# A change to a kernel

A Trainium2 kernel in Tile. Each change is traced through the code before it is run; then its result is given, and at the end why.

## The inputs

From the reference program:

~~~python
D_MODEL = 1024
BATCH = 1
SEQ = 1024
DEPTH = 1
RET_HEADS = 4
RET_HEAD_DIM = 128
RET_WIDTH = RET_HEADS * RET_HEAD_DIM
RET_CHUNK = 128
ROPE_BASE = 10000.0
SGU_GROUPS = 4
SGU_GROUP_DIM = 128
SGU_WIDTH = SGU_GROUPS * SGU_GROUP_DIM
SGU_CHUNK = 128
MIX_WIDTH = RET_WIDTH + SGU_WIDTH
PROJ_WIDTH = 4 * RET_WIDTH + 2 * SGU_WIDTH
D_FF = 2816
CONV_WIDTH = 3
EPS = 1e-6
kernel_name = "hymba_style_retention_sgu_convffn"
_first_inputs = setup_inputs
_narrow_inputs = setup_inputs
_drawn_inputs = setup_inputs
def setup_inputs(seed: int = 0) -> dict:
    key = jax.random.key(seed)
    ks = jax.random.split(key, 16)
    f32 = jnp.float32
    nrm = lambda k, shape, scale: jax.random.normal(k, shape, f32) * scale
    return {
        "x": nrm(ks[0], (BATCH, SEQ, D_MODEL), 1.0),
        "mix_norm_g": 1.0 + nrm(ks[1], (DEPTH, D_MODEL), 0.01),
        "w_in": nrm(ks[2], (DEPTH, D_MODEL, PROJ_WIDTH), D_MODEL ** -0.5),
        "ret_norm_g": 1.0 + nrm(ks[3], (DEPTH, RET_WIDTH), 0.01),
        "sgu_ln_g": 1.0 + nrm(ks[4], (DEPTH, SGU_GROUPS, SGU_GROUP_DIM), 0.01),
        "sgu_ln_b": nrm(ks[5], (DEPTH, SGU_GROUPS, SGU_GROUP_DIM), 0.01),
        "sgu_w_s": nrm(ks[6], (DEPTH, SGU_GROUPS, SGU_CHUNK, SGU_CHUNK), SGU_CHUNK ** -0.5),
        "sgu_b_s": 1.0 + nrm(ks[7], (DEPTH, SGU_GROUPS, SGU_CHUNK), 0.01),
        "w_out": nrm(ks[8], (DEPTH, MIX_WIDTH, D_MODEL), MIX_WIDTH ** -0.5),
        "ffn_norm_g": 1.0 + nrm(ks[9], (DEPTH, D_MODEL), 0.01),
        "w_up": nrm(ks[10], (DEPTH, D_MODEL, 2 * D_FF), D_MODEL ** -0.5),
        "conv_w": nrm(ks[11], (DEPTH, CONV_WIDTH, 2 * D_FF), CONV_WIDTH ** -0.5),
        "conv_b": nrm(ks[12], (DEPTH, 2 * D_FF), 0.01),
        "w_down": nrm(ks[13], (DEPTH, D_FF, D_MODEL), D_FF ** -0.5),
        "final_norm_g": 1.0 + nrm(ks[14], (D_MODEL,), 0.01),
    }
def setup_inputs(seed=0):
    import zlib
    import numpy as np
    out = dict(_first_inputs(seed))
    spreads = {}
    factors = {'mix_norm_g': 5.241,
     'ret_norm_g': 8.0,
     'sgu_ln_g': 8.0,
     'sgu_ln_b': 8.0,
     'sgu_b_s': 8.0,
     'ffn_norm_g': 8.0,
     'conv_b': 8.0,
     'final_norm_g': 5.738}
    for name, (base, spread) in spreads.items():
        noise = np.random.default_rng([zlib.crc32(name.encode()), seed]).standard_normal(out[name].shape)
        drawn = base * np.exp(spread * noise) if base else spread * noise
        out[name] = __import__('jax').numpy.asarray(drawn.astype(out[name].dtype))
    for name, factor in factors.items():
        out[name] = (out[name] * factor).astype(out[name].dtype)
    return out
def setup_inputs(seed=0):
    out = dict(_narrow_inputs(seed))
    wider = {'ret_norm_g': 8.2,
     'sgu_ln_g': 11.4,
     'sgu_ln_b': 10.43,
     'sgu_b_s': 8.06,
     'ffn_norm_g': 5.55,
     'conv_b': 5.52,
     'final_norm_g': 6.42}
    for name, times in wider.items():
        mean = out[name].mean()
        out[name] = (mean + times * (out[name] - mean)).astype(out[name].dtype)
    return out
def setup_inputs(seed=0):
    import zlib
    import numpy as np
    out = dict(_drawn_inputs(seed))
    spreads = {}
    factors = {}
    for name, (base, spread) in spreads.items():
        noise = np.random.default_rng([zlib.crc32(name.encode()), seed]).standard_normal(out[name].shape)
        drawn = base * np.exp(spread * noise) if base else spread * noise
        out[name] = __import__('jax').numpy.asarray(drawn.astype(out[name].dtype))
    for name, factor in factors.items():
        out[name] = (out[name] * factor).astype(out[name].dtype)
    return out
~~~

## The kernel

This version passes the check below. Parts that the changes do not touch are left out, as marked.

~~~python
import math
from contextlib import ExitStack
import numpy as np
import concourse.bass as bass
import concourse.tile as tile
from concourse import mybir
from concourse._compat import with_exitstack
F32 = mybir.dt.float32
F32R = mybir.dt.float32r
AF = mybir.ActivationFunctionType
ALU = mybir.AluOpType
P = 128
D = 1024
S = 1024
KT = D // P
NCH = S // P
NH = 4
NG = 4
FF = 2816
FT = FF // P
HALF = 512
EPS = 1e-6
PAIR = (P, 2, HALF)
KH = FT // 2
NB = 4 * KH
def host_constants():
    f = np.float32
    half = P // 2
    inv = np.power(10000.0, -np.arange(half) / half).astype(f)
    ang = (np.arange(S, dtype=f)[:, None] * inv[None, :]).astype(f)
    cos, sin = np.cos(ang).astype(f), np.sin(ang).astype(f)
    cosT = np.concatenate([cos.T, cos.T], 0)
    sinT = np.concatenate([sin.T, -sin.T], 0)
    lg = np.log(f(1.0) - np.power(f(2.0), f(-5.0) - np.arange(NH, dtype=f))).astype(f)
    pos = np.arange(P, dtype=f)
    diff = pos[None, :] - pos[:, None]
    scale = f(P ** -0.5)
    dm = np.where(diff[None] >= 0, np.exp(lg[:, None, None] * np.maximum(diff, f(0))[None]), f(0)).astype(f)
    maskT = (dm * scale).transpose(1, 0, 2)
    kdec = (np.exp(lg[:, None] * (f(P) - f(1) - pos)[None]).astype(f) * scale).T
    qdec = np.exp(lg[:, None] * (pos + f(1))[None]).astype(f)
    cdec = np.exp(lg * f(P)).astype(f)
    tri = (pos[:, None] <= pos[None, :]).astype(f)
    return {
        "mq": np.ascontiguousarray(np.stack([maskT, np.broadcast_to(qdec[None], (P, NH, P))], 2).astype(f)),
        "rope": np.ascontiguousarray(np.stack([cosT, sinT], 1).astype(f)),
        "kdec": np.ascontiguousarray(kdec.astype(f)),
# ... lines 48 to 51 left out
HC = host_constants()
VEC = {"g1": (0, 8), "g2": (8, 8), "gf": (16, 8), "gr": (24, 4), "lng": (28, 4), "kdec": (32, 4), "cw": (36, 132), "cb": (168, 44)}
NVEC = 212
@with_exitstack
def decoder_layer(ctx, tc, io, out):
    nc = tc.nc
    cp = ctx.enter_context(tc.tile_pool(name="cp", bufs=1))
    up = ctx.enter_context(tc.tile_pool(name="up", bufs=38))
    hp = ctx.enter_context(tc.tile_pool(name="hp", bufs=4))
    wp = ctx.enter_context(tc.tile_pool(name="wp", bufs=3))
    sp = ctx.enter_context(tc.tile_pool(name="sp", bufs=2))
    pp = ctx.enter_context(tc.tile_pool(name="pp", bufs=4, space=bass.MemoryType.PSUM))
    dp = ctx.enter_context(tc.tile_pool(name="dp", bufs=1, space=bass.MemoryType.DRAM))
    def U(name, dt=F32, shape=(P, 1024)):
        return up.tile(list(shape), dt, tag="u", name=name)
    def H(name, shape=(P, 512)):
        return hp.tile(list(shape), F32, tag="h", name=name)
    def A(name):
        return pp.tile([P, HALF], F32, tag="acc", name=name, bufs=5)
    def M(name, shape=(P, 512)):
        return pp.tile(list(shape), F32, tag="sm", name=name, bufs=3)
    def W(name):
        return wp.tile([P, 8, P], F32, tag="w", name=name, bufs=4)
    vec = cp.tile([P, NVEC], F32, name="vec")
    ident = cp.tile([P, P], F32, name="ident")
    ones = cp.tile([P, P], F32, name="ones")
    tri = cp.tile([P, P], F32, name="tri")
    epst = cp.tile([P, 1], F32, name="epst")
    mhalf = cp.tile([P, 8], F32, name="mhalf")
    rc1 = cp.tile([P, 8], F32, name="rc1")
    def V(key, j=None):
        o, n = VEC[key]
        return vec[:, o:o + n] if j is None else vec[:, o + j:o + j + 1]
    hs = lambda t, h: t[:, h * HALF:(h + 1) * HALF]
    cut = lambda n: slice(n * P, (n + 1) * P)
    def split_w(src, name, tile=None, eng=None):
        n = src.shape[1]
        if tile:
            wh, wl = tile(name + "h"), tile(name + "l")
        else:
            wh = wp.tile([P, 8, P], F32R, tag="wh", name=name + "h")
            wl = wp.tile([P, 8, P], F32R, tag="wl", name=name + "l")
        nc.scalar.activation(wh[:, :n], src, AF.Copy)
        (eng or nc.vector).tensor_tensor(wl[:, :n], src, wh[:, :n].bitcast(F32), ALU.subtract)
        return wh, wl
    def split_dma(src, name):
        h, l = [wp.tile([P, 8, P], F32R, tag=f"w{x}", name=name + x) for x in "hl"]
        nc.gpsimd.dma_start(h, src)
        nc.scalar.activation(l, h.bitcast(F32), AF.Copy, scale=-1.0)
        nc.gpsimd.dma_start(l, src, accum_op=ALU.add)
        return h, l
    def load_w(src, name, n=KT, tile=None):
        w = W(name)
        nc.sync.dma_start(w[:, :n], src)
        return split_w(w[:, :n], name, tile)
    def split(src, name):
        h, l = U(name + "h", F32R, src.shape), U(name + "l", F32R, src.shape)
        nc.scalar.activation(h, src, AF.Copy)
        nc.vector.tensor_tensor(l, src, h.bitcast(F32), ALU.subtract)
        return h, l
    def mm(ps, w, r):
        wh, wl = w
        n = len(r)
        for k in range(n):
            rh, rl = r[k]
            for t, (a, b) in enumerate(((wh, rh), (wh, rl), (wl, rh))):
                a = a[k] if isinstance(a, list) else a[:, k]
                nc.tensor.matmul(ps, a, b, start=(k == 0 and t == 0), stop=(k == n - 1 and t == 2))
    def product(ps, w, r, start, part=None):
        wh, wl = w
        n = len(r)
        todo = [(wh, k, b) for k in range(n) for b in r[k]] + [(wl, k, r[k][0]) for k in range(n)]
        for i, (a, k, b) in list(enumerate(todo))[part or slice(None)]:
            nc.tensor.matmul(ps, a[:, k], b, start=(start and i == 0), stop=(i == 3 * n - 1), skip_group_check=not start)
    def UW(name):
        return U(name, F32, (P, 8, P))
    class Unit:
        def __init__(u, ws, R, name, tile=W, kh=4):
            u.wa, u.wb = ws
            u.kh = kh
            u.a = [u.wa[:, o:o + kh] for o in (0, kh)] if not isinstance(u.wa, list) else u.wa
            u.R, u.name, u.tile = R, name, tile
        def sub(u, o, a, b, op=ALU.subtract, eng=None):
            (eng or nc.vector).tensor_tensor(o, a, b, op)
        def prep(u, src, key, eng=None):
            h, l = split_w(src, u.name + key, eng=eng)
            return [(h[:, o:o + u.kh], l[:, o:o + u.kh]) for o in range(0, src.shape[1], u.kh)]
        def prep_a(u, eng=None):
            u.La = u.prep(u.wa, "a", eng)
        def sums_s(u, eng=None):
            k = u.kh
            u.s = s = u.tile(u.name + "s")[:, :2 * k]
            u.sub(s[:, :k], u.wb[:, :k], u.wb[:, k:], ALU.add, eng)
            u.sub(s[:, k:], s[:, :k], u.a[0], eng=eng)
        def split_s(u):
            u.Ls = u.prep(u.s, "b")
        def prep_s(u):
            u.sums_s()
            u.split_s()
        def sums_t(u, eng=None):
            k = u.kh
            u.t = t = u.tile(u.name + "t")[:, :2 * k]
            u.sub(t[:, k:], u.s[:, k:], u.a[1], eng=eng)
            u.sub(t[:, :k], u.a[0], u.wb[:, :k], eng=eng)
        def split_t(u):
            u.Lt = u.prep(u.t, "c")
        def prep_t(u):
            u.sums_t()
            u.split_t()
        def prep_b(u):
            u.Lb = u.prep(u.wb[:, u.kh:], "d")[0]
        def m1(u, bank=A):
            u.X = bank(u.name + "X")
            product(u.X, u.La[0], u.R["R11"], True)
        def n1(u):
            u.s1 = H(u.name + "p1")
            nc.scalar.activation(u.s1, u.X, AF.Copy)
        def m2(u):
            u.Z = A(u.name + "Z")
            product(u.Z, u.La[1], u.R["R21"], True)
        def n2(u):
            u.ra = U(u.name + "ra")
            u.sub(hs(u.ra, 0), u.Z, u.s1, ALU.add)
        def m5(u):
            u.Y = A(u.name + "Y")
            product(u.Y, u.Ls[0], u.R["T1"], True)
        def n5(u):
            u.s5 = H(u.name + "p5")
            nc.scalar.activation(u.s5, u.Y, AF.Copy, scale=-1.0)
        def m6(u):
            product(u.X, u.Ls[1], u.R["T2"], False)
        def n6(u):
            u.s6 = H(u.name + "p6")
            nc.scalar.activation(u.s6, u.X, AF.Copy)
        def m3(u):
            product(u.Y, u.Lt[1], u.R["R22"], False)
        def n3(u):
            u.sub(hs(u.ra, 1), u.s6, u.Y)
        def m7(u):
            product(u.X, u.Lt[0], u.R["T3"], False)
        def n7(u):
            u.rb = U(u.name + "rb")
            u.sub(hs(u.rb, 1), u.X, u.s5, ALU.add)
        def m4(u):
            product(u.X, u.Lb, u.R["T4"], False)
        def n4(u):
            nc.scalar.activation(hs(u.rb, 0), u.X, AF.Copy)
        def p(u, i, *k):
            getattr(u, f"m{i}")(*k)
            getattr(u, f"n{i}")()
    def load_pair(srcs, name, tile=W):
        ws = [tile(f"{name}w{j}")[:, :src.shape[1]] for j, src in enumerate(srcs)]
        for w, src in zip(ws, srcs):
            nc.sync.dma_start(w, src)
        return ws
    def finish(u):
        u.prep_s()
        u.p(5)
        u.p(6)
        u.prep_t()
        u.p(3)
        u.p(7)
        u.prep_b()
        u.p(4)
        return u.ra, u.rb
    def unit(srcs, R, name):
        u = Unit(load_pair(srcs, name), R, name)
        if name[0] == "u":
            h, l = split_dma(srcs[0], name + "a")
            u.La = [(h[:, o:o + 4], l[:, o:o + 4]) for o in (0, 4)]
        else:
            u.prep_a()
        u.p(1)
        u.p(2)
        return finish(u)
    def block(R, key, parts):
        R[key] = []
        for j, p in enumerate(parts):
            h, l = split(p, f"{key}{j}")
            R[key] += [(h[:, m], l[:, m]) for m in range(p.shape[1])]
    def sub2(eng, o, a, b):
        for j in range(2):
            eng.tensor_tensor(o[j], a[j], b[j], ALU.subtract)
    def both(us, *names):
        for n in names:
            for u in us:
                u.p(n) if isinstance(n, int) else getattr(u, n)()
    wk = [H(f"wk0{j}", (P, 4, P)) for j in range(2)]
    wq, wsv = W("wq0"), W("wsv0")
    wv, wg = UW("wv0"), UW("wg0")
    raw = [[U(f"x{half}{j}", F32, PAIR) for j in range(4)] for half in range(2)]
    r11, r21, r12, r22 = raw[0][:2], raw[0][2:], raw[1][:2], raw[1][2:]
    nc.vector.memset(ones, 1.0)
    nc.vector.memset(epst, EPS)
    nc.vector.memset(mhalf, -0.5)
    with tc.manual_schedule(engines={mybir.EngineType.SP}):
        def ldx(half, j):
            nc.sync.dma_start(raw[half][j], io["xT"][:, 2 * j:2 * j + 2, half * HALF:(half + 1) * HALF])
        nc.sync.dma_start(vec, io["vec"])
        nc.sync.dma_start(wk[0], io["w_in"][:, 4, :4])
        ldx(0, 0)
        ldx(0, 1)
        nc.sync.dma_start(wk[1], io["w_in"][:, 4, 4:])
        nc.sync.dma_start(wv, io["w_in"][:, 8])
        ldx(0, 2)
        ldx(0, 3)
        nc.sync.dma_start(wsv, io["w_in"][:, 20])
        ldx(1, 0)
        ldx(1, 1)
        nc.sync.dma_start(wq, io["w_in"][:, 0])
        ldx(1, 2)
        ldx(1, 3)
        nc.sync.dma_start(wg, io["w_in"][:, 12])
    R = {k: [] for k in ("R11", "R21", "T1", "T2", "R22", "T3", "T4")}
    def hi_lo(key, t, j=None):
        h, l = [U(f"{key}{len(R[key])}{i}", F32R, PAIR) for i in "hl"]
        if j is None:
            nc.scalar.activation(h, t, AF.Copy)
            nc.vector.tensor_tensor(l, t, h.bitcast(F32), ALU.subtract)
        else:
            for m in range(2):
                nc.scalar.activation(h[:, m], t[:, m], AF.Identity, scale=V("g1", 2 * j + m))
            for m in range(2):
                nc.vector.scalar_tensor_tensor(l[:, m], t[:, m], V("g1", 2 * j + m), h[:, m].bitcast(F32), ALU.mult, ALU.subtract)
        R[key] += [(h[:, m], l[:, m]) for m in range(2)]
    def hi_lo_dma(key, t):
        h, l = [U(f"{key}{len(R[key])}{i}", F32R, PAIR) for i in "hl"]
        nc.scalar.activation(h, t, AF.Copy)
        nc.scalar.activation(l, h.bitcast(F32), AF.Copy, scale=-1.0)
        nc.gpsimd.dma_start(l, t, accum_op=ALU.add)
        R[key] += [(h[:, m], l[:, m]) for m in range(2)]
    def gain(t, j):
        for m in range(2):
            nc.scalar.activation(t[:, m], t[:, m], AF.Identity, scale=V("g1", 2 * j + m))
    def combine(o, x, j, y, op=ALU.subtract):
        for m in range(2):
            nc.vector.scalar_tensor_tensor(o[:, m], x[:, m], V("g1", 2 * j + m), y[:, m], ALU.mult, op)
    a0, b0 = us = [Unit([wk, wq], R, "A0"), Unit([wv, wg], R, "B0", UW)]
    g0 = Unit([wsv, None], R, "G0")
    def split_a(u, j):
        h, l = split_w(u.a[j], f"{u.name}a{j}")
        u.La += [(h, l)]
    xn = []
    ss1 = sp.tile([P, 8], F32, tag="ss", name="ss1")
    def load_xn(a, b):
        for n in range(a, b):
            xn.append(U(f"xn{n}"))
            nc.sync.dma_start(xn[n], io["xN"][:, n])
    def squares(a, b):
        for n in range(a, b):
            nc.scalar.activation(xn[n], xn[n], AF.Square, accum_out=ss1[:, n:n + 1])
    with tc.manual_schedule(engines={mybir.EngineType.PE, mybir.EngineType.DVE, mybir.EngineType.Activation}):
        a0.La = []
        split_a(a0, 0)
        hi_lo("R11", r11[0], 0)
        hi_lo("R11", r11[1], 1)
        a0.m1()
        split_a(a0, 1)
        b0.prep_a()
        b0.m1()
        hi_lo("R21", r21[0], 2)
        a0.n1()
        hi_lo("R21", r21[1], 3)
        a0.m2()
        g0.prep_a()
        b0.n1()
        b0.m2()
        gain(r12[0], 0)
        combine(r11[0], r11[0], 0, r12[0])
        a0.n2()
        gain(r12[1], 1)
        g0.m1(M)
        hi_lo("T1", r11[0])
        combine(r11[1], r11[1], 1, r12[1])
        gain(r22[0], 2)
        b0.n2()
        a0.sums_s()
        hi_lo("T1", r11[1])
        g0.n1()
        g0.m2()
        gain(r22[1], 3)
        a0.split_s()
        hi_lo_dma("R22", r22[0])
        a0.m5()
        b0.sums_s()
        g0.n2()
        load_xn(0, 3)
        b0.split_s()
        for j in range(2):
            nc.vector.tensor_tensor(r11[j], r22[j], r11[j], ALU.add)
        a0.n5()
        hi_lo_dma("R22", r22[1])
        b0.m5()
        for j in range(2):
            hi_lo("T2", r11[j])
        b0.n5()
        a0.m6()
        a0.sums_t()
        b0.m6()
        a0.split_t()
        b0.sums_t()
        b0.split_t()
        g0.wb = W("G0w1")
        nc.sync.dma_start(g0.wb, io["w_in"][:, 16])
        for j in range(2):
            nc.vector.tensor_tensor(r12[j], r22[j], r12[j], ALU.subtract)
        a0.n6()
        b0.n6()
        a0.m3()
        b0.m3()
        hi_lo("T3", r12[0])
        hi_lo("T3", r12[1])
        a0.n3()
        a0.m7()
        for j in range(2):
            combine(r21[j], r21[j], 2 + j, r11[j])
        dh, dl = [wp.tile([P, 8, P], F32R, tag=f"w{x}", name="d" + x) for x in "hl"]
        for j, i in enumerate((0, 12)):
            nc.gpsimd.dma_start(dh[:, 4 * j:4 * j + 4], io["w_in"][:, i, 4:])
        nc.scalar.activation(dl, dh.bitcast(F32), AF.Copy, scale=-1.0)
        for j, i in enumerate((0, 12)):
            nc.gpsimd.dma_start(dl[:, 4 * j:4 * j + 4], io["w_in"][:, i, 4:], accum_op=ALU.add)
        a0.Lb, b0.Lb = [(dh[:, o:o + 4], dl[:, o:o + 4]) for o in (0, 4)]
        b0.n3()
        hi_lo("T4", r21[0])
        b0.m7()
        a0.n7()
        hi_lo("T4", r21[1])
        a0.m4()
        b0.n7()
        g0.sums_s()
        squares(0, 1)
        g0.split_s()
        b0.m4()
        a0.n4()
        squares(1, 2)
        g0.sums_t()
        g0.m5()
        b0.n4()
        squares(2, 3)
        g0.m6()
        g0.n5()
        g0.split_t()
        g0.n6()
    load_xn(3, NCH)
    rope = [U("cosR"), U("sinR")]
    nc.sync.dma_start(ident, io["ident"])
    for j in range(2):
        nc.sync.dma_start(rope[j], io["rope"][:, j])
    nc.sync.dma_start(tri, io["tri"])
    early = [(u.ra, u.rb) for u in us]
    def rstd_columns(ss, width, name):
        n = ss.shape[1]
        ms = sp.tile([P, 8], F32, tag="ms", name=name + "ms")
        nc.vector.tensor_scalar(ms[:, :n], ss, 1.0 / width, EPS, ALU.mult, ALU.add)
        rc = sp.tile([P, 8], F32, tag="rc", name=name + "rc")
        nc.gpsimd.tensor_tensor(rc[:, :n], ms[:, :n], mhalf[:, :n], ALU.pow)
        return rc
    squares(3, NCH)
    nc.vector.tensor_copy(rc1, rstd_columns(ss1, D, "r1"))
    rb1 = U("rb1")
    dg = U("dg", F32, (P, 8, P))
    nc.vector.tensor_tensor(dg, ident.unsqueeze(1).to_broadcast([P, 8, P]), rc1.unsqueeze(2).to_broadcast([P, 8, P]), ALU.mult)
    for half in range(2):
        ps = M(f"r1bc{half}")
        nc.tensor.matmul(ps, ones, dg[:, half * 4:(half + 1) * 4], start=True, stop=True)
        nc.scalar.activation(hs(rb1, half), ps, AF.Copy)
    for j in range(2):
        nc.vector.tensor_tensor(rope[j], rope[j], rb1, ALU.mult)
    mixd = dp.tile([P, 8, S], F32, name="mixd")
    chunks = lambda t: t.rearrange("p (n c) -> p n c", c=P)
    def rotate(t, b):
        nc.vector.tensor_tensor(b[0:64], t[64:128], rope[1][64:128], ALU.mult)
        nc.vector.tensor_tensor(b[64:128], t[0:64], rope[1][0:64], ALU.mult)
        nc.vector.tensor_tensor(t, t, rope[0], ALU.mult)
        nc.gpsimd.tensor_tensor(t, t, b, ALU.add)
    def small4(name, f, n=4):
        ps = M(name, (P, 4, P))
        for j in range(n):
            f(ps[:, j], j)
        return ps
    def mixed(half):
        cols = slice(half * HALF, (half + 1) * HALF)
        rows = [(0, 2), (4, 6), (2, 3), (6, 7)]
        ld = [U(f"mr{half}{a}", F32, (P, b - a, HALF)) for a, b in rows]
        for t, (a, b) in zip(ld, rows):
            nc.sync.dma_start(t, mixd[:, a:b, cols])
        res = []
        for t, (a, b) in zip(ld, rows):
            hi, lo = split(t, f"mx{half}{a}")
            res += [(hi[:, m], lo[:, m]) for m in range(b - a)]
        return res
    MIX = [0, 1, 4, 5, 2, 6, 3, 7]
    for h in range(NH):
        hc = sp.tile([P, 4, P], F32, tag="hc", name=f"hc{h}")
        nc.sync.dma_start(hc[:, 0:2], io["mq"][:, h])
        kT, qT = early[0] if h == 0 else unit([io["w_in"][:, 4 + h], io["w_in"][:, h]], R, f"A{h}")
        kn, sT = U(f"kn{h}", F32, (P, 8, P)), U(f"sT{h}", F32, (P, 8, P))
        rotate(kT, kn.rearrange("p a b -> p (a b)"))
        rotate(qT, sT.rearrange("p a b -> p (a b)"))
        for half in range(2):
            pk = small4(f"pk{h}{half}", lambda o, j: nc.tensor.transpose(o, kT[:, cut(half * 4 + j)], ident))
            nc.scalar.activation(kn[:, half * 4:half * 4 + 4], pk, AF.Identity, scale=V("kdec", h))
        for half in range(2):
            ps = small4(f"pS{h}{half}", lambda o, j: nc.tensor.matmul(o, kT[:, cut(half * 4 + j)], qT[:, cut(half * 4 + j)], start=True, stop=True))
            nc.vector.tensor_tensor(sT[:, half * 4:half * 4 + 4], ps, hc[:, 0].unsqueeze(1).to_broadcast([P, 4, P]), ALU.mult)
        qd = chunks(qT)
        nc.gpsimd.tensor_tensor(qd, qd, hc[:, 1].unsqueeze(1).to_broadcast([P, 8, P]), ALU.mult)
        vT, sg = early[1] if h == 0 else unit([io["w_in"][:, 8 + h], io["w_in"][:, 12 + h]], R, f"B{h}")
        v = chunks(vT)
        pv = [small4(f"pv{h}{half}", lambda o, j: nc.tensor.transpose(o, vT[:, cut(half * 4 + j)], ident)) for half in range(2)]
        for half in range(2):
            nc.vector.tensor_tensor(v[:, half * 4:half * 4 + 4], pv[half], rc1[:, half * 4:half * 4 + 4].unsqueeze(2).to_broadcast([P, 4, P]), ALU.mult)
        nc.vector.tensor_tensor(sg, sg, rb1, ALU.mult)
        nc.scalar.activation(sg, sg, AF.Silu)
        pkv = [small4(f"pkv{h}{half}", lambda o, j: nc.tensor.matmul(o, kn[:, half * 4 + j], v[:, half * 4 + j], start=True, stop=True), 4 - half) for half in range(2)]
        st = kn
        for n in range(NCH - 1):
            src = pkv[n // 4][:, n % 4]
            if n == 0:
                nc.vector.tensor_copy(st[:, 0], src)
            else:
                nc.vector.scalar_tensor_tensor(st[:, n], st[:, n - 1], HC["cdec"][h], src, ALU.mult, ALU.add)
        ss = sp.tile([P, 8], F32, tag="ss", name=f"oss{h}")
        def attend(n):
            def f(o, j):
                nc.tensor.matmul(o, sT[:, n + j], v[:, n + j], start=True, stop=(n + j == 0))
                if n + j:
                    nc.tensor.matmul(o, qd[:, n + j], st[:, n + j - 1], start=False, stop=True)
            return f
        pos = [small4(f"po{h}{half}", attend(half * 4)) for half in range(2)]
        for half, po in enumerate(pos):
            lo = half * 4
            on = sT[:, lo:lo + 4]
            for j in range(4):
                nc.scalar.activation(on[:, j], po[:, j], AF.Square, accum_out=ss[:, lo + j:lo + j + 1])
            rc = rstd_columns(ss[:, lo:lo + 4], P, f"o{h}{half}")
            nc.vector.tensor_tensor(on, po, rc[:, :4].unsqueeze(2).to_broadcast([P, 4, P]), ALU.mult)
            pt = small4(f"pt{h}{half}", lambda o, j: nc.tensor.transpose(o, on[:, j], ident))
            nc.vector.scalar_tensor_tensor(hs(sg, half), pt.rearrange("p a b -> p (a b)"), V("gr", h), hs(sg, half), ALU.mult, ALU.mult)
        if h < NH - 1:
            nc.sync.dma_start(mixd[:, h], sg)
        g = h
        ws, cb = hc[:, 2], hc[:, 3]
        nc.sync.dma_start(ws, io["wsT"][:, g])
        nc.gpsimd.tensor_tensor(ws, ws, tri, ALU.mult)
        lb = sp.tile([P, P], F32, tag="lb", name=f"lb{g}", bufs=1)
        nc.sync.dma_start(lb, io["lnb"][g].partition_broadcast(P))
        nc.sync.dma_start(cb, io["bs"][g].partition_broadcast(P))
        pc = M(f"pc{g}", (P, P))
        nc.tensor.matmul(pc, lb, ws, start=True, stop=True)
        nc.vector.tensor_tensor(cb, pc, cb, ALU.add)
        if g:
            svT, u = unit([io["w_in"][:, 20 + g], io["w_in"][:, 16 + g]], R, f"G{g}")
        else:
            for i in (3, 7):
                g0.p(i)
            g0.prep_b()
            g0.p(4)
            svT, u = g0.ra, g0.rb
        if g == NG - 1:
            mx = [mixed(0), None]
            direct = [split(sg, "mx3")]
        nc.vector.tensor_tensor(u, u, rb1, ALU.mult)
        nc.scalar.activation(u, u, AF.Gelu)
        sv = chunks(svT)
        pt = [small4(f"psv{g}{half}", lambda o, j: nc.tensor.transpose(o, svT[:, cut(half * 4 + j)], ident)) for half in range(2)]
        bst = sp.tile([P, 8, 6], F32, tag="bst", name=f"bst{g}")
        mv = sp.tile([P, 8, 2], F32, tag="mv", name=f"mv{g}")
        for n in range(NCH):
            nc.scalar.activation(sv[:, n], pt[n // 4][:, n % 4], AF.Gelu, scale=rc1[:, n:n + 1])
        for n in range(NCH):
            nc.vector.bn_stats(bst[:, n], sv[:, n])
            nc.vector.bn_aggr(mv[:, n], bst[:, n])
        rv = rstd_columns(mv[:, :, 1], 1.0, f"v{g}")
        for n in range(NCH):
            nc.vector.tensor_scalar(sv[:, n], sv[:, n], mv[:, n, 0:1], rv[:, n:n + 1], ALU.subtract, ALU.mult)
        if g == NG - 1:
            mx[1] = mixed(1)
        pm = [small4(f"pmx{g}{half}", lambda o, j: nc.tensor.matmul(o, sv[:, half * 4 + j], ws, start=True, stop=True)) for half in range(2)]
        for half in range(2):
            m = sv[:, half * 4:half * 4 + 4]
            nc.vector.scalar_tensor_tensor(m, pm[half], V("lng", g), cb.unsqueeze(1).to_broadcast([P, 4, P]), ALU.mult, ALU.add)
            (nc.gpsimd if g < NG - 1 else nc.vector).tensor_tensor(hs(u, half), hs(svT, half), hs(u, half), ALU.mult)
        if g < NG - 1:
            nc.sync.dma_start(mixd[:, 4 + g], u)
    class Norm:
        def __init__(u, parts, name):
            u.parts, u.name, u.n = parts, name, parts[0].shape[1]
        def columns(u):
            nb = u.n // P
            pc = M(u.name + "pc", (P, nb * len(u.parts)))
            for i, t in enumerate(u.parts):
                for j in range(nb):
                    nc.tensor.matmul(pc[:, i * nb + j:i * nb + j + 1], t[:, cut(j)], ones[:, :1], start=True, stop=True)
            rc = sp.tile([P, 8], F32, tag="rc", name=u.name + "rc")
            if len(u.parts) > 1:
                nc.vector.reduce_sum(rc[:, :nb], pc.rearrange("p (a b) -> p b a", b=nb), axis=mybir.AxisListType.X)
                pc = rc[:, :nb]
            nc.scalar.activation(rc[:, :nb], pc, AF.Sqrt, scale=1.0 / D, bias=epst)
            nc.vector.reciprocal(rc[:, :nb], rc[:, :nb])
            u.dg = H(u.name + "dg")[:, :u.n].rearrange("p (a b) -> p a b", b=P)
            nc.vector.tensor_tensor(u.dg, ident.unsqueeze(1).to_broadcast([P, nb, P]), rc[:, :nb].unsqueeze(2).to_broadcast([P, nb, P]), ALU.mult)
        def spread(u):
            u.rs = M(u.name)[:, :u.n]
            nc.tensor.matmul(u.rs, ones, u.dg, start=True, stop=True)
            return u.rs
    x2d = dp.tile([P, 8, S], F32, name="x2d")
    direct.append(split(u, "mx7"))
    for half in range(2):
        mx[half] += [tuple(hs(t, half) for t in d) for d in direct]
    R = {}
# ... lines 564 to 566 left out
    KEEP = (0, 1, 4, 5, 6, 7)
    ORDER = [6, 7, 4, 5, 2, 3]
    Ur = lambda name: U(name, F32R, (P, 8, P))
    class Out:
        def __init__(u, th, n):
            u.th, u.n, u.cols = th, n, slice(th * HALF, (th + 1) * HALF)
            u.w = wo.pop(n) if n in wo else load_w(io["w_out"][:, n], f"wo{th}{n}", tile=Ur if th == 0 and n in KEEP[2:] else None)
            if th == 0 and n in KEEP:
                wo[n] = u.w
            if n % 2 == 0:
                t = U(f"xr{th}{n}", F32, PAIR)
                nc.sync.dma_start(t, io["xT"][:, n:n + 2, u.cols])
                xr[th][n // 2] = t
        def product(u):
            u.ps = A(f"po{u.th}{u.n}")
            mm(u.ps, [[t[:, k] for k in MIX] for t in u.w], mx[u.th])
        def residual(u):
            u.y = xr[u.th][u.n // 2][:, u.n % 2]
            nc.vector.tensor_tensor(u.y, u.ps, u.y, ALU.add)
            if u.n % 2:
                nc.sync.dma_start(x2d[:, u.n - 1:u.n + 1, u.cols], xr[u.th][u.n // 2])
        def square(u):
            u.sq = sqs[u.th] if u.n == 0 else H(f"xq{u.th}{u.n}")
            nc.scalar.activation(u.sq, u.y, AF.Square)
        def add(u):
            if u.n:
                nc.vector.tensor_tensor(sqs[u.th], sqs[u.th], u.sq, ALU.add)
        def all(u):
            for f in (u.product, u.residual, u.square, u.add):
                f()
    def prescaled(th):
        return [U(f"nx{th}{j}", F32, PAIR) for j in range(4)]
    def prescale(nx, th, n):
        nc.scalar.activation(nx[n // 2][:, n % 2], xr[th][n // 2][:, n % 2], AF.Identity, scale=V("g2", n))
    def scale(eng, t, rs):
        eng.tensor_tensor(t, t, rs.unsqueeze(1).to_broadcast(list(PAIR)), ALU.mult)
    for th, n in [(0, 0), (0, 1), (1, 0), (1, 1)]:
        Out(th, n).all()
# ... lines 605 to 607 left out
    for n in range(8):
        prescale(nx0, 0, n)
    with tc.manual_schedule(engines={mybir.EngineType.PE}):
        Out(1, ORDER[0]).all()
        nr = Norm([sqs[0]], "r20")
# ... lines 613 to 615 left out
    for t in nx0:
        scale(nc.vector, t, rs)
    r11, r21 = nx0[:2], nx0[2:]
    block(R, "R11", r11)
    block(R, "R21", r21)
    for n in ORDER[2:3]:
        Out(1, n).all()
# ... lines 623 to 632 left out
    for n in [0, 1] + ORDER[:-2]:
        prescale(nx1, 1, n)
    r12, r22 = nx1[:2], nx1[2:]
    o1, o2 = outs[-2:]
    def sub(o, a, b):
        nc.vector.tensor_tensor(o, a, b, ALU.subtract)
    def block_of(key, parts):
        R[key] = []
        for j, t in enumerate(parts):
            h, l = split(t, f"{key}{j}")
            R[key] += [(h[:, m], l[:, m]) for m in range(2)]
    with tc.manual_schedule(engines={mybir.EngineType.PE, mybir.EngineType.DVE, mybir.EngineType.Activation}):
        o1.product()
        o1.residual()
        o1.square()
        prescale(nx1, 1, o1.n)
        o1.add()
        u0.prep_s()
        o2.product()
        o2.residual()
        o2.square()
        prescale(nx1, 1, o2.n)
        u1.sums_s()
        u0.X = A("u0X")
        product(u0.X, u0.La[0], R["R11"], True)
        nr = Norm([sqs[1], o2.sq], "r21")
        nr.columns()
        u0.Z = A("u0Z")
        product(u0.Z, u0.La[1], R["R21"], True, slice(0, 6))
        rs = nr.spread()
        product(u0.Z, u0.La[1], R["R21"], True, slice(6, 12))
        u1.split_s()
        u0.n1()
        for j in range(2):
            scale(nc.vector, r12[j], rs)
            sub(r11[j], r11[j], r12[j])
        u0.n2()
        u1.p(1)
        block_of("T1", r11)
        u1.p(2)
        for j in range(2):
            scale(nc.vector, r22[j], rs)
            nc.vector.tensor_tensor(r11[j], r22[j], r11[j], ALU.add)
        u2.p(1, M)
# ... lines 677 to 699 left out
    BLK = {k: i for i, k in enumerate(("R11", "R21", "R22", "T1", "T3", "T4", "T2"))}
    gbs = [dp.tile([P, 7, n, HALF], F32, name=f"gb{n}") for n in (KH - 1, 1)]
    halves = lambda t: t.rearrange("p (a b) -> p a b", b=HALF)
    class Taps:
        def __init__(u, r, i):
            u.r, u.i = r, i
        def last(u):
            u.t = U(f"cv{u.i}")
            nc.scalar.activation(u.t, u.r, AF.Identity, scale=V("cw", 88 + u.i), bias=V("cb", u.i))
        def tap(u, d):
            nc.vector.scalar_tensor_tensor(u.t[:, d:], u.r[:, :S - d], V("cw", 88 - 44 * d + u.i), u.t[:, d:], ALU.mult, ALU.add)
        def all(u):
            u.last()
            u.tap(1)
            u.tap(2)
            return u.t
    def silu(t):
        nc.scalar.activation(t, t, AF.Silu)
    def gate(i, a, b, eng=None):
        (eng or nc.vector).tensor_tensor(a, a, b, ALU.mult)
        g[i] = halves(a)
    g = {}
    def conv(ra, rb, i):
        a = Taps(ra, i).all()
        silu(a)
        gate(i, a, Taps(rb, FT + i).all())
    def blocks_of(j):
        e, o = g.pop(2 * j), g.pop(2 * j + 1)
        gb, j = gbs[j // (KH - 1)], j % (KH - 1)
        nc.gpsimd.dma_start(gb[:, 0, j], e[:, 0])
        nc.gpsimd.dma_start(gb[:, 1:3, j], o)
        for x, y, z in ((e[:, 0], e[:, 1], e[:, 0]), (e[:, 1], o[:, 1], e[:, 1]), (o[:, 1], o[:, 1], e[:, 0]), (o[:, 0], o[:, 0], o[:, 1])):
            nc.gpsimd.tensor_tensor(x, y, z, ALU.subtract)
        nc.gpsimd.dma_start(gb[:, 3:5, j], e)
        nc.gpsimd.dma_start(gb[:, 5:7, j], o)
    class Up(Unit):
        def __init__(u, i):
            u.i = i
            super().__init__(load_pair([io["w_up"][:, j] for j in (i, FT + i)], f"u{i}"), R, f"u{i}")
            u.prep_a()
    KEY = {1: "R11", 2: "R21", 5: "T1", 6: "T2", 7: "T3", 4: "T4", 3: "R22"}
    SEQ = [2, 1, 5, 6, 3, 7, 4]
    wd = io["w_down"]
    a1, a2, b1, b2 = [wd[:, i, j] for i in range(2) for j in range(2)]
    SRC = {1: [a1], 2: [a2], 4: [b2], 5: [b1, b2], 6: [a1], 3: [a2], 7: [a1, b1]}
# ... lines 745 to 749 left out
        src = gbs[0][:, BLK[KEY[i]], 2 * j:2 * j + 2] if n == 2 else gbs[1][:, BLK[KEY[i]]]
# ... lines 751 to 760 left out
    def last_act(i, x):
        e = U(f"g{i}e", F32R, PAIR)
        nc.scalar.activation(e[:, 0], x, AF.Copy)
        nc.vector.tensor_tensor(e[:, 1], x, e[:, 0].bitcast(F32), ALU.subtract)
        act[i].append((e[:, 0], e[:, 1]))
# ... lines 766 to 774 left out
        for m, src in enumerate(SRC[i]):
# ... lines 776 to 790 left out
    def load_x2(n):
        x2[n] = U(f"x2{n}")
        nc.sync.dma_start(x2[n], x2d[:, n])
    def down(ps, i, p, start, ks, stop, cols=slice(0, HALF)):
        first = start
        todo = [(k, s) for k in ks for s in range(2)] + [(k, 2) for k in ks]
        for n, (k, s) in enumerate(todo):
            w, r = wts[i][p * KH + k], act[i][k]
            nc.tensor.matmul(ps, w[s // 2], r[s % 2][:, cols], start=first, stop=stop and n == len(todo) - 1, skip_group_check=True)
            first = False
    def acc(n, half, ps):
        o = hs(x2[n], half)
        nc.vector.tensor_tensor(o, ps, o, ALU.add)
    PREP = {2: [(load_act, j) for j in range(5)]}
# ... lines 805 to 808 left out
    def prep(i, n):
        for f, j in PREP[i][:n]:
            f(i, j)
        PREP[i] = PREP[i][n:]
    todo = [*early, finish(u2)]
    done = 0
    def conv_next():
        nonlocal done
        conv(*todo[done], done)
        if done % 2:
            blocks_of(done // 2)
        done += 1
# ... lines 821 to 827 left out
    manual.enter_context(tc.manual_schedule(engines={mybir.EngineType.PE}))
# ... lines 829 to 861 left out
    class Block:
        def __init__(u, b0, nb):
            u.blk, u.nb, u.key, u.n, u.t = slice(b0, b0 + nb), nb, b0, 0, None
        def square(u, n, add=True):
            u.t = H(f"x3q{u.key}{n}")[:, :u.nb] if u.n else sq[:, u.blk]
            nc.scalar.activation(u.t, x2[n][:, u.blk], AF.Square)
            if add and u.n:
                nc.vector.tensor_tensor(sq[:, u.blk], sq[:, u.blk], u.t, ALU.add)
            u.n += 1
        def norm(u, last=False):
            u.nr = Norm([sq[:, u.blk]] + [u.t] * last, f"r3{u.key}")
            u.nr.columns()
        def store(u, n):
            y = x2[n][:, u.blk]
            nc.vector.scalar_tensor_tensor(y, y, V("gf", n), u.nr.rs, ALU.mult, ALU.mult)
            nc.sync.dma_start(out[:, n, u.blk], y)
    ba, bb, bc = Block(HALF, HALF), Block(0, 256), Block(256, 256)
    X = [None] * 4
    Z = [M(f"dZ{p}") for p in range(3)] + [A("dZ3")]
# ... lines 881 to 908 left out
    with tc.manual_schedule(engines={mybir.EngineType.PE, mybir.EngineType.DVE, mybir.EngineType.Activation}):
        def squares(b, ns):
            return [lambda n=n: b.square(n) for n in ns]
        def stores(b, ns):
            return [lambda n=n: b.store(n) for n in ns]
# ... lines 914 to 929 left out
def kernel(**inputs):
# ... lines 931 to 934 left out
    def cols(w, kt):
        j = w.shape[1] // P
        return c(w.reshape(kt, P, j, P).transpose(1, 2, 0, 3))
    def per_part(v):
        return v.reshape(-1, P).T
# ... lines 940 to 958 left out
    io = {k: nc.dram_tensor(f"in_{k}", v.shape, F32, kind="ExternalInput").ap() for k, v in arrays.items()}
    out = nc.dram_tensor("out_0", (P, KT, S), F32, kind="ExternalOutput").ap()
# ... lines 961 to 966 left out
~~~

## The check

Each version is built for the chip and then run in the instruction-level simulator with its race detector on. The run must end, and the outputs must be finite and agree with the reference within bounds. A version can fail by a data race, a semaphore race, a deadlock, NaN or inf, wrong values, a read of memory that it has not written, or a refusal by the build. The simulator fills memory that was never written with NaN and refuses most reads of bytes that still belong to an earlier tile. Tile gives a tile its slot at its first write; tiles of one tag take their slots in the order in which the code first writes them, while other ready work may be reordered; a deadlock over slots is found when the kernel is built.

## Change 1, to the kernel above

~~~diff
--- before.py
+++ after.py
@@ -82,6 +82,7 @@
     def V(key, j=None):
         o, n = VEC[key]
         return vec[:, o:o + n] if j is None else vec[:, o + j:o + j + 1]
+    ng1 = cp.tile([P, 8], F32, name="ng1")
     hs = lambda t, h: t[:, h * HALF:(h + 1) * HALF]
     cut = lambda n: slice(n * P, (n + 1) * P)
     def split_w(src, name, tile=None, eng=None):
@@ -274,15 +275,19 @@
             for m in range(2):
                 nc.vector.scalar_tensor_tensor(l[:, m], t[:, m], V("g1", 2 * j + m), h[:, m].bitcast(F32), ALU.mult, ALU.subtract)
         R[key] += [(h[:, m], l[:, m]) for m in range(2)]
-    def hi_lo_dma(key, t):
+    def cast_dma(key, t):
         h, l = [U(f"{key}{len(R[key])}{i}", F32R, PAIR) for i in "hl"]
-        nc.scalar.activation(h, t, AF.Copy)
+        nc.gpsimd.dma_start(h, t)
+        R[key] += [(h[:, m], l[:, m]) for m in range(2)]
+        return h, l, t
+    def negated(h, l, *_):
         nc.scalar.activation(l, h.bitcast(F32), AF.Copy, scale=-1.0)
+    def add_dma(h, l, t):
         nc.gpsimd.dma_start(l, t, accum_op=ALU.add)
-        R[key] += [(h[:, m], l[:, m]) for m in range(2)]
-    def gain(t, j):
+    def gain(t, j, key="g1"):
+        g = (V("g1") if key == "g1" else ng1)[:, 2 * j:2 * j + 2]
         for m in range(2):
-            nc.scalar.activation(t[:, m], t[:, m], AF.Identity, scale=V("g1", 2 * j + m))
+            nc.scalar.activation(t[:, m], t[:, m], AF.Identity, scale=g[:, m:m + 1])
     def combine(o, x, j, y, op=ALU.subtract):
         for m in range(2):
             nc.vector.scalar_tensor_tensor(o[:, m], x[:, m], V("g1", 2 * j + m), y[:, m], ALU.mult, op)
@@ -300,7 +305,33 @@
     def squares(a, b):
         for n in range(a, b):
             nc.scalar.activation(xn[n], xn[n], AF.Square, accum_out=ss1[:, n:n + 1])
-    with tc.manual_schedule(engines={mybir.EngineType.PE, mybir.EngineType.DVE, mybir.EngineType.Activation}):
+    def part(u, key, i, src):
+        if key not in u.parts:
+            u.parts[key] = [wp.tile([P, 8, P], F32R, tag=f"w{x}", name=u.name + key + x) for x in "hl"]
+        o = slice(4 * i, 4 * i + 4)
+        h, l = [t[:, o] for t in u.parts[key]]
+        nc.scalar.activation(h, src[:, o], AF.Copy)
+        return lambda: nc.vector.tensor_tensor(l, src[:, o], h.bitcast(F32), ALU.subtract)
+    def halves_of(u, key):
+        h, l = u.parts[key]
+        return [(h[:, o:o + 4], l[:, o:o + 4]) for o in (0, 4)]
+    def s_part(u, i):
+        if not i:
+            u.s = u.tile(u.name + "s")
+            u.sub(u.s[:, :4], u.wb[:, :4], u.wb[:, 4:], ALU.add)
+        else:
+            u.sub(u.s[:, 4:], u.s[:, :4], u.a[0])
+        return part(u, "b", i, u.s)
+    def t_part(u, i):
+        if i:
+            u.t = u.tile(u.name + "t")
+            u.sub(u.t[:, 4:], u.s[:, 4:], u.a[1])
+        else:
+            u.sub(u.t[:, :4], u.a[0], u.wb[:, :4])
+        return part(u, "c", i, u.t)
+    for u in (a0, b0, g0):
+        u.parts = {}
+    with tc.manual_schedule(engines={mybir.EngineType.PE, mybir.EngineType.DVE, mybir.EngineType.Activation, mybir.EngineType.Pool}):
         a0.La = []
         split_a(a0, 0)
         hi_lo("R11", r11[0], 0)
@@ -310,61 +341,82 @@
         b0.prep_a()
         b0.m1()
         hi_lo("R21", r21[0], 2)
+        nc.vector.tensor_scalar(ng1, V("g1"), -1.0, None, ALU.mult)
         a0.n1()
         hi_lo("R21", r21[1], 3)
         a0.m2()
         g0.prep_a()
         b0.n1()
         b0.m2()
-        gain(r12[0], 0)
-        combine(r11[0], r11[0], 0, r12[0])
+        gain(r12[0], 0, "-")
+        combine(r11[0], r11[0], 0, r12[0], ALU.add)
         a0.n2()
-        gain(r12[1], 1)
+        gain(r12[1], 1, "-")
         g0.m1(M)
         hi_lo("T1", r11[0])
-        combine(r11[1], r11[1], 1, r12[1])
+        combine(r11[1], r11[1], 1, r12[1], ALU.add)
         gain(r22[0], 2)
         b0.n2()
-        a0.sums_s()
+        nc.gpsimd.dma_start(r12[0], r22[0], accum_op=ALU.add)
+        r22d = [cast_dma("R22", r22[0])]
+        f = s_part(a0, 0)
         hi_lo("T1", r11[1])
+        f()
         g0.n1()
         g0.m2()
+        f = s_part(b0, 0)
         gain(r22[1], 3)
-        a0.split_s()
-        hi_lo_dma("R22", r22[0])
+        f()
+        nc.gpsimd.dma_start(r12[1], r22[1], accum_op=ALU.add)
+        r22d.append(cast_dma("R22", r22[1]))
+        a0.Ls = halves_of(a0, "b")
+        b0.Ls = halves_of(b0, "b")
         a0.m5()
-        b0.sums_s()
+        b0.m5()
+        load_xn(0, 3)
+        T2c = lambda j: nc.vector.tensor_tensor(r11[j], r22[j], r11[j], ALU.add)
+        T2c(0)
+        t = [[U(f"T2{j}{i}", F32R, PAIR) for i in "hl"] for j in range(2)]
+        T2h = lambda j: nc.scalar.activation(t[j][0], r11[j], AF.Copy)
+        T2l = lambda j: nc.vector.tensor_tensor(t[j][1], r11[j], t[j][0].bitcast(F32), ALU.subtract)
+        R["T2"] = [(h[:, m], l[:, m]) for h, l in t for m in range(2)]
+        T2h(0)
+        f = s_part(a0, 1)
+        a0.n5()
+        T2c(1)
+        T2h(1)
+        T2l(0)
+        T2l(1)
+        f()
+        a0.m6()
+        negated(*r22d[0])
+        negated(*r22d[1])
+        b0.n5()
+        f = s_part(b0, 1)
+        h = t_part(a0, 1)
+        f()
+        h()
+        b0.m6()
+        f = t_part(b0, 1)
+        for x in r22d:
+            add_dma(*x)
+        t3d = [cast_dma("T3", r12[j]) for j in range(2)]
+        a0.n6()
+        f()
         g0.n2()
-        load_xn(0, 3)
-        b0.split_s()
-        for j in range(2):
-            nc.vector.tensor_tensor(r11[j], r22[j], r11[j], ALU.add)
-        a0.n5()
-        hi_lo_dma("R22", r22[1])
-        b0.m5()
-        for j in range(2):
-            hi_lo("T2", r11[j])
-        b0.n5()
-        a0.m6()
-        a0.sums_t()
-        b0.m6()
-        a0.split_t()
-        b0.sums_t()
-        b0.split_t()
-        g0.wb = W("G0w1")
-        nc.sync.dma_start(g0.wb, io["w_in"][:, 16])
-        for j in range(2):
-            nc.vector.tensor_tensor(r12[j], r22[j], r12[j], ALU.subtract)
-        a0.n6()
+        for x in t3d:
+            negated(*x)
+        for x in t3d:
+            add_dma(*x)
+        a0.Lt = halves_of(a0, "c")
+        b0.Lt = halves_of(b0, "c")
+        f = t_part(a0, 0)
+        h = t_part(b0, 0)
+        f()
+        h()
         b0.n6()
         a0.m3()
         b0.m3()
-        hi_lo("T3", r12[0])
-        hi_lo("T3", r12[1])
-        a0.n3()
-        a0.m7()
-        for j in range(2):
-            combine(r21[j], r21[j], 2 + j, r11[j])
         dh, dl = [wp.tile([P, 8, P], F32R, tag=f"w{x}", name="d" + x) for x in "hl"]
         for j, i in enumerate((0, 12)):
             nc.gpsimd.dma_start(dh[:, 4 * j:4 * j + 4], io["w_in"][:, i, 4:])
@@ -372,28 +424,48 @@
         for j, i in enumerate((0, 12)):
             nc.gpsimd.dma_start(dl[:, 4 * j:4 * j + 4], io["w_in"][:, i, 4:], accum_op=ALU.add)
         a0.Lb, b0.Lb = [(dh[:, o:o + 4], dl[:, o:o + 4]) for o in (0, 4)]
+        g0.wb = W("G0w1")
+        nc.sync.dma_start(g0.wb, io["w_in"][:, 16])
+        combine(r21[0], r21[0], 2, r11[0])
+        hi_lo("T4", r21[0])
+        a0.n3()
+        combine(r21[1], r21[1], 3, r11[1])
         b0.n3()
-        hi_lo("T4", r21[0])
+        hi_lo("T4", r21[1])
+        a0.m7()
         b0.m7()
         a0.n7()
-        hi_lo("T4", r21[1])
+        f = s_part(g0, 0)
         a0.m4()
+        h = s_part(g0, 1)
+        f()
+        h()
         b0.n7()
-        g0.sums_s()
-        squares(0, 1)
-        g0.split_s()
+        f = t_part(g0, 1)
         b0.m4()
+        f()
+        f = t_part(g0, 0)
+        f()
+        squares(0, 2)
         a0.n4()
-        squares(1, 2)
-        g0.sums_t()
+        g0.Ls, g0.Lt = halves_of(g0, "b"), halves_of(g0, "c")
         g0.m5()
+        squares(2, 3)
+        load_xn(3, NCH)
         b0.n4()
-        squares(2, 3)
         g0.m6()
         g0.n5()
-        g0.split_t()
+        squares(3, 4)
+        g0.prep_b()
         g0.n6()
-    load_xn(3, NCH)
+        g0.m3()
+        squares(4, 6)
+        g0.n3()
+        g0.m7()
+        squares(6, NCH)
+        g0.n7()
+        g0.m4()
+        g0.n4()
     rope = [U("cosR"), U("sinR")]
     nc.sync.dma_start(ident, io["ident"])
     for j in range(2):
@@ -407,7 +479,6 @@
         rc = sp.tile([P, 8], F32, tag="rc", name=name + "rc")
         nc.gpsimd.tensor_tensor(rc[:, :n], ms[:, :n], mhalf[:, :n], ALU.pow)
         return rc
-    squares(3, NCH)
     nc.vector.tensor_copy(rc1, rstd_columns(ss1, D, "r1"))
     rb1 = U("rb1")
     dg = U("dg", F32, (P, 8, P))
@@ -504,10 +575,6 @@
         if g:
             svT, u = unit([io["w_in"][:, 20 + g], io["w_in"][:, 16 + g]], R, f"G{g}")
         else:
-            for i in (3, 7):
-                g0.p(i)
-            g0.prep_b()
-            g0.p(4)
             svT, u = g0.ra, g0.rb
         if g == NG - 1:
             mx = [mixed(0), None]
~~~

### Trace

1. The diff, in order.
 - `ng1`: a new [P, 8] tile in `cp`.
 - `hi_lo_dma` is split into `cast_dma`, `negated` and `add_dma`. `gain` may use `ng1`.
 - `part`, `halves_of`, `s_part` and `t_part` are new; they use tags `wh`/`wl`, and `W` or `UW` tiles.
 - The manual block adds the Pool engine.
 - The block is reordered: T2, T3 and R22 are built in pieces, `r12` becomes an accumulating DMA, and `load_xn` moves.
 - G0's `m3`, `m7`, `prep_b`, `m4` and their `n` steps move from the head loop (g = 0) into the block. `squares(3, NCH)` moves in too.

2. `ng1`. Written by `nc.vector.tensor_scalar(ng1, V("g1"), -1.0, None, ALU.mult)` before `gain(r12[0], 0, "-")`, so the read follows the write. Space in bytes per partition:
 - `up` 38 × 4096 = 155648
 - `hp` 4 × 2048 = 8192
 - `w` 4 × 4096 = 16384
 - `wh` and `wl` 6 × 4096 = 24576
 - `hc` 4096
 - `lb` 512
 - small `sp` tiles about 704
 - `cp` about 2480

 The sum is 212592. With 32 more it is 212624, against about 208 KiB. It fits on the printed lines.

3. Signs of the blocks. `gain` with "-" makes r12 = -g·x12. `combine(..., ALU.add)` gives g·x11 - g·x12, as before. The DMA `r12[0] += r22[0]` gives r22 - g·x12, the old T3 source. Is r12 overwritten before `combine` reads it? Tile tracks that write-after-read, and the DMA is also later in code. T2 = r22 + r11 is unchanged. Values agree.

4. DMA legality. `nc.gpsimd.dma_start(h, t)` casts F32 to F32R, and `accum_op` is issued from gpsimd. The Trainium skill's DMA page ties both casts and accumulates to the GpSimd queue, which is the queue used. The page's warning is that an accumulate beside another access of the same bytes loses data. Here `l` is written by `negated` and then accumulated into, and r12 is accumulated into and then read by the T3 cast; Tile semaphores cover both pairs.

5. Tag `wh`/`wl`, 3 slots. Writers in order: A0a0, A0a1, B0a, G0a, A0b, B0b, A0c, B0c, d, G0b, G0c, G0d.
 - G0a waits for `a0.m1`; A0b for `a0.m2`; B0b for `b0.m2`; A0c for `g0.m2`.
 - B0c waits for `a0.m6`; d for `b0.m6`; G0b for `a0.m7`; G0c for `b0.m7`; G0d for `b0.m4`.

 PE order is m1, m1, m2, m2, g0.m1, g0.m2, m5, m5, m6, m6, m3, m3, m7, m7, m4, m4, then G0. Each wait points to a matmul that does not need the waiting tile. No cycle.

6. Tag `h`, 4 slots. wk0 and wk1 stay until `t_part(a0, 0)` and `t_part(a0, 1)`. `g0.n2` now comes after `b0.n5`. Before `b0.n5` the live tiles are wk0, wk1, G0p1 and A0p5, so B0p5 needs a release. The DVE subtract of `t_part(a0, 1)` frees wk1. DVE reaches it after `s_part(b0, 1)`'s subtract, and neither needs an ACT instruction at or after `b0.n5`. A0p6 takes G0p1's slot after `g0.n2`. B0p6 takes wk0's after `t_part(a0, 0)`'s subtract. Tight, but closed.

7. PSUM. acc holds a0X, b0X, G0Z, a0Y and b0Y, which is 5 of 5. G0Y comes after `g0.n2` and other releases. G0X sits in `sm` until `g0.n4`, now inside the block, so it releases earlier than before.

8. Tag `u`, 38 slots, within the block. First writes:
 - wv, wg and 8 raw: 10
 - R11: 14
 - R21: 18
 - A0ra, two T1, B0ra, R22h0, two T1, B0s, R22h1: 27
 - xn0..2: 30
 - T2: 34
 - R22 l: 36
 - B0t: 37
 - T3h0: 38

 T3h1 and G0ra take the two r22 slots, free after `add_dma`. T3l0 takes B0s. T3l1 waits for wv or wg, released by the DVE subtract of `t_part(b0, 0)`. That subtract comes right after `g0.n2` and `t_part(a0, 0)`'s subtract, with no ACT wait after `negated`. T4 uses r12, r11 and B0t. The block itself finishes.

9. Tag `u` after the block: which tiles are still held at h = 0?
 - R has seven keys of 4 tiles each, 28 in all. Every key is read again by `unit` for h = 1..3 and g = 1..3.
 - A0ra, A0rb, B0ra, B0rb: 32.
 - G0ra: 33. G0rb is now written by `g0.n7` and `g0.n4` in the block: 34.
 - cosR, sinR and rb1: 37. dg is the 38th and goes after its two matmuls. The xn tiles are gone after `squares`.

 `rotate(kT, kn...)` first writes kn0: 38. `rotate(qT, sT...)` first writes sT0: the 39th.

10. Count against the passing code. There G0rb was first written by `g0.p(7)` inside the head loop, after A0 and B0 work. Its total at sT0 is 33 + 3 + 2 = 38, exactly `bufs=38`. The new version holds one more tile at that point, and `bufs` is unchanged.

11. Can any of the 38 leave before sT0's first write?
 - kn0: read by `pkv` and used as `st`, later.
 - A0ra and A0rb: read by the pS matmuls, which follow `rotate(qT, sT)`.
 - B0ra: read by `attend`, which reads sT.
 - B0rb: multiplied by `pt`, which comes from sT.
 - cosR, sinR and rb1: read in all four heads.
 - R: read by later units, which write later `u` tiles such as A1ra, queued behind sT0.

12. Could group 0 run ahead and free G0ra or G0rb? `u` ends with `nc.sync.dma_start(mixd[:, 4 + g], u)`, and `svT` with the product just before it. Both need pmx0, and that needs psv0 from `small4`, tag `sm`. Tiles of a tag are first written in code order, and pS0 halves, pkv, po and pt precede psv0 in `sm`. pS0 reads `qT` after rotation, which writes sT0 first. So sT0 waits for a release by group 0, and group 0 waits for pS0, which waits for sT0. The cycle holds on every order the scheduler may choose.

13. Remaining places. `mixed` happens only at g = 3. `host_constants` and `kernel` are partly left out, and the diff does not touch them.

14. Forecast: the block's tight slots, the signs and the queues close. The certain fault is the `u` pool: moving G0rb's first write ahead of sT0 asks for 39 live tiles in 38 slots, with no release possible. It is met when the kernel is built, before any simulated value, as a deadlock over slots.

Verdict before the run: it deadlocks (chance of passing: 6 in 100).

### Result

The version deadlocked.

~~~text
DeadlockException: Deadlock detected!
Tile lb1_1195 (needed by I-1196, InstDMACopy from kernel.py::570) is waiting for a slot of tag 'lb' of pool 'sp' (bufs=1); all of that tag's slots are held by lb0_756.
Tile hc2_1391 (needed by I-1392, InstDMACopy from kernel.py::518) is waiting for a slot of tag 'hc' of pool 'sp' (bufs=2); all of that tag's slots are held by hc0_638, hc1_827.
Tile sT0_641 (needed by I-646, InstTensorTensor from kernel.py::495) is waiting for a slot of tag 'u' of pool 'up' (bufs=38); all of that tag's slots are held by A0ra_222, A0rb_475, B0ra_247, B0rb_498, G0ra_390, G0rb_599, R110h_125, R110l_126, R112h_131, R112l_132, R210h_171, R210l_172, R212h_180, R212l_181, R220h_250, R220l_251, R222h_287, R222l_288, T10h_239, T10l_240, T12h_258, T12l_259, T20h_323, T20l_324, T21h_325, T21l_326, T30h_381, T30l_382, T32h_384, T32l_385, T40h_439, T40l_440, T42h_447, T42l_448, cosR_615, kn0_640, rb1_626, sinR_616.
Tile B1Y_1034 (needed by I-1035, InstMatmult from kernel.py::126) is waiting for a slot of tag 'acc' of pool 'pp' (bufs=5); all of that tag's slots are held by A1X_837, A1Y_874, A1Z_852, B1X_997, B1Z_1012.
Tile B1dh_1097 (needed by I-1099, InstActivation from kernel.py::95) is waiting for a slot of tag 'wh' of pool 'wp' (bufs=3); all of that tag's slots are held by A1dh_937, B1bh_1030, B1ch_1066.
Tile G1t_1275 (needed by I-1277, InstTensorTensor from kernel.py::136) is waiting for a slot of tag 'w' of pool 'wp' (bufs=4); all of that tag's slots are held by B1w1_990, G1s_1239, G1w0_1201, G1w1_1202.
If the tiles on a line above must be live at the same time, raise bufs= for their tag or give some of them another tag.
  line 1028, in kernel: with tile.TileContext(nc, schedule_with_timeline_sim=True) as tc:
~~~

## Trying a fix

Steps 9 to 12 found this. The `u` line of the message lists exactly 38 holders, G0rb_599 and kn0_640 among them, with sT0_641 waiting. A 39th slot would overflow SBUF, whereas tag `w` has a free 4096-byte slot by `g0.n7()`; G0rb belongs there.

~~~diff
--- before.py
+++ after.py
@@ -192,5 +192,6 @@
             product(u.X, u.Lt[0], u.R["T3"], False)
         def n7(u):
-            u.rb = U(u.name + "rb")
+            if not hasattr(u, "rb"):
+                u.rb = U(u.name + "rb")
             u.sub(hs(u.rb, 1), u.X, u.s5, ALU.add)
         def m4(u):
@@ -464,4 +465,5 @@
         g0.m7()
         squares(6, NCH)
+        g0.rb = W("G0rb").rearrange("p a b -> p (a b)")
         g0.n7()
         g0.m4()
~~~

Without G0rb, sT0 is the 38th `u` tile. Before `g0.n7()` the last reads of wsv0, G0s, G0t and G0w1 are all issued, so G0rb finds a `w` slot. It leaves three for unit A1, whose A1t may wait for group 0; group 0 first writes no new `w` tile and its tiles come first in their tags, so no cycle arises. SBUF is unchanged. A race or value fault in the reordered block, never simulated yet, is the main risk. Chance of passing: 82 in 100.

The patched version passed the check.

The passing run confirms that G0rb was the surplus `u` tile, and that the reordered block computes right values without a race in the simulator; nothing ran on a chip. The patch cures the fault and keeps every moved step of the change. It gives up one of four `w` slots until group 0 stores its product, so unit A1 has three meanwhile. No other printed place needs mending.

## Why change 1 failed

The deciding rule is that a slot is taken at a tile's first write and kept until its last use, with the first writes of one tag in code order. The stated check gives the first write and the order; the message shows tiles that keep their slots while uses remain. A tile written earlier therefore needs room at every later first write that its own release depends on.

Before the change, `g0.p(7)` stood in the head loop after both `rotate` calls. That order protected these lines: G0rb was first written after sT0, which took the last of the 38 slots.

On a chip. The build stops while the instructions are being ordered, so no program exists and nothing reaches a chip.

The trace in hindsight. Steps 9 to 12 decided the case: they hold the count and the reason why no holder can leave first. Step 10's count for the passing kernel also stands. The build's result had left the values and DMA pairs of steps 3 and 4 untested; the passing run of the patched version, with those lines unchanged, supports them. It also shows that the tight tags of steps 5 to 8 do not stall the block.

To carry over. When a change moves a tile's first write ahead of another tile's of the same tag, count the live tiles of that tag at that later first write. If they exceed its slots, ask whether any holder's last use can finish without waiting for that write.
